# A change to a kernel

A Trainium2 kernel in Tile. Each change is traced through the code before it is run; then its result is given, and at the end why.

## The inputs

From the reference program:

~~~python
D_MODEL = 1024
BATCH = 1
SEQ = 1024
DEPTH = 1
MIX_WIDTH = D_MODEL
ATT_WIDTH = MIX_WIDTH // 2
GMLP_WIDTH = MIX_WIDTH - ATT_WIDTH
ATT_HEAD_DIM = 64
N_ATT_HEADS = ATT_WIDTH // ATT_HEAD_DIM
N_GMLP_GROUPS = 8
GMLP_GROUP_DIM = GMLP_WIDTH // N_GMLP_GROUPS
CHUNK = 128
Q_BLOCK = 128
D_FF = 2816
CONV_WIDTH = 3
EPS = 1e-6
Q_END = ATT_WIDTH
K_END = 2 * ATT_WIDTH
V_END = 3 * ATT_WIDTH
U_END = V_END + GMLP_WIDTH
G_END = U_END + GMLP_WIDTH
IN_COLS = G_END + N_ATT_HEADS
kernel_name = "fox_gmlp_convffn_hybrid"
_drawn_inputs = setup_inputs
def setup_inputs(seed: int = 0) -> dict:
    key = jax.random.key(seed)
    ks = jax.random.split(key, 16)
    f32 = jnp.float32
    x = jax.random.normal(ks[0], (BATCH, SEQ, D_MODEL), f32)
    norm_mix_g = 1.0 + 0.02 * jax.random.normal(ks[1], (DEPTH, D_MODEL), f32)
    w_in = jax.random.normal(ks[2], (DEPTH, D_MODEL, IN_COLS), f32) * D_MODEL ** -0.5
    b_forget = 2.0 + 0.5 * jax.random.normal(ks[3], (DEPTH, N_ATT_HEADS), f32)
    gmlp_norm_g = 1.0 + 0.02 * jax.random.normal(ks[4], (DEPTH, GMLP_WIDTH), f32)
    w_spatial = jax.random.normal(ks[5], (DEPTH, N_GMLP_GROUPS, CHUNK, CHUNK), f32) * CHUNK ** -0.5
    b_spatial = 1.0 + 0.1 * jax.random.normal(ks[6], (DEPTH, N_GMLP_GROUPS, CHUNK), f32)
    w_out = jax.random.normal(ks[7], (DEPTH, MIX_WIDTH, D_MODEL), f32) * MIX_WIDTH ** -0.5
    norm_ffn_g = 1.0 + 0.02 * jax.random.normal(ks[8], (DEPTH, D_MODEL), f32)
    w_up = jax.random.normal(ks[9], (DEPTH, D_MODEL, 2 * D_FF), f32) * D_MODEL ** -0.5
    conv_w = jax.random.normal(ks[10], (DEPTH, CONV_WIDTH, 2 * D_FF), f32) * CONV_WIDTH ** -0.5
    conv_b = 0.01 * jax.random.normal(ks[11], (DEPTH, 2 * D_FF), f32)
    w_down = jax.random.normal(ks[12], (DEPTH, D_FF, D_MODEL), f32) * D_FF ** -0.5
    norm_final_g = 1.0 + 0.02 * jax.random.normal(ks[13], (D_MODEL,), f32)
    return {"x": x, "norm_mix_g": norm_mix_g, "w_in": w_in, "b_forget": b_forget,
            "gmlp_norm_g": gmlp_norm_g, "w_spatial": w_spatial, "b_spatial": b_spatial,
            "w_out": w_out, "norm_ffn_g": norm_ffn_g, "w_up": w_up, "conv_w": conv_w,
            "conv_b": conv_b, "w_down": w_down, "norm_final_g": norm_final_g}
def setup_inputs(seed=0):
    import zlib
    import numpy as np
    out = dict(_drawn_inputs(seed))
    spreads = {}
    factors = {'norm_mix_g': 3.543,
     'gmlp_norm_g': 8.0,
     'norm_ffn_g': 4.552,
     'conv_b': 22.153,
     'norm_final_g': 7.537}
    for name, (base, spread) in spreads.items():
        noise = np.random.default_rng([zlib.crc32(name.encode()), seed]).standard_normal(out[name].shape)
        drawn = base * np.exp(spread * noise) if base else spread * noise
        out[name] = __import__('jax').numpy.asarray(drawn.astype(out[name].dtype))
    for name, factor in factors.items():
        out[name] = (out[name] * factor).astype(out[name].dtype)
    return out
~~~

## The kernel

This version passes the check below. Parts that the changes do not touch are left out, as marked.

~~~python
from contextlib import ExitStack
import concourse.bass as bass
import concourse.tile as tile
from concourse import mybir
from concourse.masks import make_identity
from concourse._compat import with_exitstack
F32 = mybir.dt.float32
F32R = mybir.dt.float32r
BF16 = mybir.dt.bfloat16
AF = mybir.ActivationFunctionType
ALU = mybir.AluOpType
AX = mybir.AxisListType
P = 128
EPS = 1e-6
BIG = 3.0e38
NFF = 22
FILLS = [1, 2] * 10 + [2] + [0] * 11
FCFG = ("b", 4, 4)
C_G1, C_BS, C_CW = 0, 8, 16
# ... lines 20 to 26 stand in the diff
    cst = ctx.enter_context(tc.tile_pool(name="cst", bufs=1))
    sml = ctx.enter_context(tc.tile_pool(name="sml", bufs=4))
    early = tc.alloc_tile_pool(name="early", bufs=1)
    raws = tc.alloc_tile_pool(name="raws", bufs=1, side="right")
    late = tc.alloc_tile_pool(name="late", bufs=1, side="right")
    drm = ctx.enter_context(tc.tile_pool(name="drm", bufs=1, space=bass.MemoryType.DRAM))
    FILL = FILLS
    FTAG, FB, BB = FCFG
    psa = ctx.enter_context(tc.tile_pool(name="psa", bufs=4, space=bass.MemoryType.PSUM))
    uid = [0]
# ... lines 37 to 44 stand in the diff
    def bank():
        return psa.tile([P, 512], F32, tag="b", bufs=BB, name=nm("pb"))
    def fbank():
        return psa.tile([P, 512], F32, tag=FTAG, bufs=FB, name=nm("pf"))
    def sbank():
        return psa.tile([P, 512], F32, tag="s", name=nm("ps"))
    def f32(ap):
        return ap.bitcast(F32)
    cp = cst.tile([P, C_N], F32, name="cp")
    sp.dma_start(out=cp, in_=cpk)
    g1 = cp[:, C_G1:C_G1 + 8]
    bs = cp[:, C_BS:C_BS + 8]
    eps = cst.tile([P, 1], F32, name="eps")
    one = cst.tile([P, 1], F32, name="one")
    lim = cst.tile([P, 1], F32, name="lim")
    dve.memset(eps, EPS)
    dve.memset(one, 1.0)
    dve.memset(lim, BIG)
    ident = cst.tile([P, P], F32, name="ident")
    make_identity(nc, ident)
    identb = cst.tile([P, P], BF16, name="identb")
    dve.tensor_copy(identb, ident)
    maskb = cst.tile([P, P], BF16, name="maskb")
    pool.memset(maskb, 0.0)
# ... lines 69 to 76 stand in the diff
    qd = drm.tile([8, 2, 64, 1024], F32, name="qd")
    kd = drm.tile([8, 2, 64, 1024], F32, name="kd")
    rbd = drm.tile([8, P], F32, name="rbd")
    ncd = drm.tile([8, 1024], F32, name="ncd")
    hpd = drm.tile([8, P, 1024], F32, name="hpd")
# ... lines 82 to 104 stand in the diff
            act.copy(h, src)
        elif hi_eng == "pool":
            pool.tensor_copy(h, src)
        else:
            dve.tensor_copy(h, src)
        eng = dve if lo_eng == "dve" else pool
        return eng.tensor_tensor(out=l, in0=src, in1=f32(h), op=ALU.subtract)
    gates = {}
    def behind(inst, key):
# ... lines 114 to 232 stand in the diff
        dve.tensor_scalar(out=z, in0=z, scalar1=bf_sb[:, 0:1], scalar2=None, op0=ALU.add)
        dve.scalar_tensor_tensor(out=e, in0=z, scalar=-1.0, in1=z, op0=ALU.mult, op1=ALU.max)
        act.activation(e, e, AF.Exp, scale=-1.0)
        act.activation(e, e, AF.Ln, bias=one[0:8, 0:1])
        dve.tensor_scalar(out=z, in0=z, scalar1=-1.0, scalar2=0.0, op0=ALU.mult, op1=ALU.max)
# ... lines 238 to 266 stand in the diff
                ps = bank()
                for t in range(4):
                    pe.transpose(ps[:, t * P:(t + 1) * P], ut[hf][:, t, c * P:(c + 1) * P], ident)
# ... lines 270 to 310 stand in the diff
        sp.dma_start(out=f32(B2[0:64, :]), in_=kd[h, 1])
        sp.dma_start(out=f32(B2[64:128, :]), in_=kd[h, 0])
        if hh == 0:
            attF[p] = sb("H", [P, 2, 1024])
        rs = sml.tile([P, 8], F32, tag="rs", name=nm("rs"))
        po = None
        tlow = sb("H", [P, 10 * P])
        for i in order:
# ... lines 319 to 348 left out
            for k0 in range(0, 2 * i + 2, 2):
                pt = sb("pt", [P, 2, 512], F32R)
# ... lines 351 to 375 left out
        rt = sb("t01", [8, P])
# ... lines 377 to 379 left out
        sp.dma_start(out=rsd[h], in_=rt)
        sp.dma_start(out=attF[p][hh * 64:hh * 64 + 64, 1, :],
                     in_=rsd[h].rearrange("a b -> (a b)").unsqueeze(0).to_broadcast((64, 1024)))
        if hh == 1:
            attT[p] = sb("A" if p < 2 else "G", [P, 2, 1024], F32R)
            f = attF[p]
            for o, eng in (((slice(0, 1024), pool),) if p < 3 else ((slice(0, 512), dve), (slice(512, 1024), dve))):
                eng.tensor_tensor(out=f[:, 0, o], in0=f[:, 0, o], in1=f[:, 1, o], op=ALU.mult)
                act.copy(attT[p][:, 0, o], f[:, 0, o])
                eng.tensor_tensor(out=attT[p][:, 1, o], in0=f[:, 0, o], in1=f32(attT[p][:, 0, o]), op=ALU.subtract)
    def sg_out():
        for hf in range(2):
            o = slice(hf * 512, hf * 512 + 512)
            whs = []
# ... lines 394 to 412 stand in the diff
    filler = sg_out()
    wo = []
    def wo_load():
# ... lines 416 to 424 stand in the diff
                pass
            wo_load()
        att_head(h)
    ss2 = cst.tile([P, 8], F32, name="ss2")
    early.release()
    upl = tc.alloc_tile_pool(name="upl", bufs=1, reuse_waits="tile")
    xtp = tc.alloc_tile_pool(name="xtp", bufs=1, reuse_waits="tile")
    g2b = xtp.tile([P, 1024], F32, name="g2b")
    sp.dma_start(out=g2b, in_=g2r.to_broadcast((P, 1024)))
    XB = {}
    def xb_tile(pool_, n):
        XB[n] = pool_.tile([P, 2, 4, 512], F32R, tag="x" + n, bufs=1, name="x" + n)
    for n in ("B11", "B21", "T2", "T3"):
# ... lines 438 to 441 left out
    def upw_a(i):
        wr = sb("raw", [P, 2, 512])
        sp.dma_start(out=wr, in_=wup[i, :, 2:4, :])
# ... lines 445 to 452 left out
    def upw_b(i, out):
        a11, a12 = out["ra"][:, 0, :], out["ra"][:, 1, :]
        wr = sb("raw", [P, 2, 512])
        sp.dma_start(out=wr, in_=wup[i, :, 0:2, :])
        a21, a22 = wr[:, 0, :], wr[:, 1, :]
        s = [ut_(upl, "sg", [P, 512], F32, 4) for _ in range(4)]
        pool.tensor_tensor(out=s[0], in0=a21, in1=a22, op=ALU.add)
        pool.tensor_tensor(out=s[1], in0=s[0], in1=a11, op=ALU.add)
        pool.tensor_tensor(out=s[2], in0=a21, in1=a11, op=ALU.add)
        pool.tensor_tensor(out=s[3], in0=s[1], in1=a12, op=ALU.add)
        src = {"A22": a22, "S1": s[0], "S2": s[1], "S3": s[2], "S4": s[3]}
        def split(names):
            for n in names:
                t = ut_(upr, "whb", [P, 2, 512], F32R, 6)
                behind(split_w(src[n], (t[:, 0], t[:, 1])), "sums")
                out[n] = t
            return out
        return split
    h2 = [None] * 8
# ... lines 472 to 482 stand in the diff
    def hadd(tt, hf, ps):
        o = slice(hf * 512, hf * 512 + 512)
        dve.tensor_tensor(out=h2[tt][:, o], in0=ps, in1=h2[tt][:, o], op=ALU.add)
    def norm2(tt):
        xn[tt] = ut_(xtp, "xn", [P, 1024], F32, 2)
        r = ss2[:, tt:tt + 1]
        act.activation(xn[tt], h2[tt], AF.Square, accum_out=r)
        act.activation(r, r, AF.Sqrt, bias=eps[:, 0:1], scale=1.0 / 1024)
        dve.reciprocal(r, r)
        dve.scalar_tensor_tensor(out=xn[tt], in0=h2[tt], scalar=r, in1=g2b, op0=ALU.mult, op1=ALU.mult)
        sp.dma_start(out=h2d[tt], in_=h2[tt])
    def lo_of(n, c, src):
        dve.tensor_tensor(out=XB[n][:, 1, :, c], in0=src, in1=f32(XB[n][:, 0, :, c]), op=ALU.subtract)
    def hl_of(n, c, src):
        act.copy(XB[n][:, 0, :, c], src)
        lo_of(n, c, src)
    def flip(tt):
        c = slice((tt % 4) * P, (tt % 4) * P + P)
        pp = []
        for kh in range(2):
# ... lines 503 to 513 left out
        b11, b21, b22 = (xt[n][:, :, c] for n in ("B11", "B21", "B22"))
        t3 = ut_(xtp, "t3", [P, 4, P], F32, 1)
        t2 = ut_(xtp, "t2", [P, 4, P], F32, 1)
# ... lines 517 to 524 left out
    AHEAD = 2
    WA = [upw_a(i) for i in range(AHEAD)]
    W = [WA[0][1](("A11", "A12"))]
    first = (0, 4, 1, 5)
    banks8 = {(tt, hf): (bank() if hf == 0 else sbank()) for tt in first for hf in range(2)}
    for tt in first:
        for hf in range(2):
            wmm(tt, hf, banks8[tt, hf], (0, 1, 2))
    prev = None
    for tt in (0, 4, 1, 5, 2, 6, 3, 7):
        hload(tt)
        for hf in range(2):
# ... lines 537 to 551 left out
    upr = tc.alloc_tile_pool(name="upr", bufs=1, side="right", reuse_waits="tile")
    for n in ("T1", "T4", "B22"):
        xb_tile(upr, n)
    def product(ps, w, xb, first, last):
        n = 0
        for k in range(4):
            ks = slice(k * P, (k + 1) * P)
            for wi, xi in ((0, 0), (0, 1), (1, 0)):
                pe.matmul(ps, w[:, wi, ks], xb[:, xi, k, :], start=(first and n == 0), stop=(n == 11),
                          skip_group_check=True)
                n += 1
    def psq(tag):
        return psa.tile([P, 512], F32, tag="b" if tag in "ab" else "s", bufs=4, name=nm("q" + tag))
    ahead = []
# ... lines 566 to 584 left out
    def up_a(i, w):
        qa = psq("a")
        x1 = ut_(pst_[0], "u", [P, 512], F32, 5)
# ... lines 588 to 591 left out
    def up_a2(i, w, st):
        qa, x1, ha = st
# ... lines 594 to 597 left out
        act.activation(c, h, AF.Identity, bias=cp[:, C_CB + ch:C_CB + ch + 1], scale=w[2])
# ... lines 599 to 602 left out
    def up_b(i, w, st, early_a2, nxt):
        qa, x1, ha = st
        pp = pst_[0]
        qb = psq("c" if i == 0 else "b")
        product(qb, w["S2"], XB["T2"], True, True)
        next(nxt)
        u2 = ut_(pp, "u", [P, 512], F32, 5)
        dve.tensor_tensor(out=u2, in0=qb, in1=x1, op=ALU.subtract)
        qc = psq("c")
        product(qc, w["S3"], XB["T3"], True, True)
        u3 = ut_(pp, "u", [P, 512], F32, 5)
# ... lines 614 to 616 left out
        qd_ = psq("d")
# ... lines 618 to 622 left out
        st = next(nxt)
# ... lines 624 to 650 left out
    pst_ = [tc.alloc_tile_pool(name="pst", bufs=1, reuse_waits="tile")]
    sts = []
    for i in range(AHEAD):
        x1 = ut_(pst_[0], "u", [P, 512], F32, 5)
# ... lines 655 to 660 left out
    def nxt_of(i):
        if i + 1 == NFF:
            while True:
                yield None
        if i + 1 < AHEAD:
            w, wb = W[i + 1], WB[i + 1]
            wa = lambda names: None
        else:
            w, wa = upw_a(i + 1)
            wb = upw_b(i + 1, w)
            W.append(w)
        yield None
        wa(("A11",))
        wb(("S2",))
        yield sts[i + 1] if i + 1 < AHEAD else up_a(i + 1, w)
        wa(("A12",))
        wb(("S3",))
        yield None
        wb(("S1", "A22", "S4"))
        yield None
    st = sts[0]
    for i in range(NFF):
        if i == 2:
            gates.clear()
        st = up_b(i, W[i], st, i < AHEAD, nxt_of(i))
    pst_[0].release()
    dn = tc.alloc_tile_pool(name="dn", bufs=1, reuse_waits="tile")
# ... lines 688 to 690 left out
    banks = [psa.tile([P, 512], F32, tag="b" if j < 4 else "s", bufs=4, name="k%d" % j) for j in range(8)]
# ... lines 692 to 703 left out
        sp.dma_start(out=wd[p_][:, b, :], in_=wdn[(2 * p_ + b // 2) * P:(2 * p_ + b // 2 + 1) * P, (b % 2) * 512:(b % 2) * 512 + 512])
    def dprod(xn_, wsrc, bk, first, wb=None, tail=1):
        def prep(p_):
            xr = dt_("xr", [P, 512], F32)
# ... lines 708 to 712 left out
            src = wsrc(p_)
            wh = dt_("wh", [P, 2, 512], F32R)
            split_w(src, (wh[:, 0], wh[:, 1]))
            return xh, wh
        def step(m, p_, xh, wh):
            ms = slice(m * P, (m + 1) * P)
# ... lines 719 to 721 left out
        for p_ in range(NP - tail):
            xh, wh = prep(p_)
# ... lines 724 to 731 left out
    def t1(p_):
# ... lines 733 to 735 left out
    def t2(p_):
# ... lines 737 to 739 left out
    def t3(p_):
# ... lines 741 to 747 left out
    lo, hi = slice(0, 512), slice(512, 1024)
    dprod("A11", blk(0), 0, True, 0)
    x1, x3, u2 = ([t[:, m, :] for m in range(4)] for t in big)
# ... lines 751 to 753 left out
    sp.dma_start(out=gfb, in_=gfr.to_broadcast((P, 1024)))
    for tt in range(8):
        y[tt] = dn.tile([P, 1024], F32, name="y%d" % tt)
        sp.dma_start(out=y[tt], in_=h2d[tt])
# ... lines 758 to 774 left out
        act.activation(r, r, AF.Sqrt, bias=eps[:, 0:1], scale=1.0 / 1024)
# ... lines 776 to 780 left out
        sp.dma_start(out=out[tt * P:(tt + 1) * P, :], in_=y[tt])
# ... lines 782 to 796 left out
    dprod("A22", t4, 4, False, tail=3)
    for m in range(4):
        dve.tensor_tensor(out=y[4 + m][:, lo], in0=y[4 + m][:, lo], in1=banks[4 + m], op=ALU.subtract)
        act.activation(x3[m], y[4 + m][:, lo], AF.Square, accum_out=ssf[:, 4 + m, 0:1])
        finish(4 + m, hi)
    dn.release()
    upl.release()
    upr.release()
    raws.release()
def layouts(inp):
    import numpy as np
    g = {n: np.asarray(a) for n, a in inp.items()}
# ... lines 809 to 818 stand in the diff
    col = lambda v: v.reshape(8, P).T
    cpk = np.concatenate([col(g["norm_mix_g"][0]), g["b_spatial"][0].T, cw, cb], axis=1)
    w_out = g["w_out"][0]
# ... lines 822 to 828 stand in the diff
    return {n: np.ascontiguousarray(a) for n, a in r.items()}
def kernel(**inputs):
    import numpy as np
    import concourse.bacc as bacc
    from concourse.bass_utils import run_bass_kernel_spmd
    arrays = layouts(inputs)
    nc = bacc.Bacc("TRN2", target_bir_lowering=False, num_devices=1, dynamic_dma_scratch_size=1024)
# ... lines 836 to 838 left out
    with tile.TileContext(nc) as tc:
        block_kernel(tc, **args)
    r = run_bass_kernel_spmd(nc, [arrays], core_ids=[0])
    return np.ascontiguousarray(r.results[0]["out"])[None]
~~~

## The check

Each version is built for the chip and then run in the instruction-level simulator with its race detector on. The run must end, and the outputs must be finite and agree with the reference within bounds. A version can fail by a data race, a semaphore race, a deadlock, NaN or inf, wrong values, a read of memory that it has not written, or a refusal by the build. The simulator fills memory that was never written with NaN and refuses most reads of bytes that still belong to an earlier tile. Tile gives a tile its slot at its first write; tiles of one tag take their slots in the order in which the code first writes them, while other ready work may be reordered; a deadlock over slots is found when the kernel is built. The race detector takes semaphore waits and drains, with what follows from them, as order. Queue order serves between TensorE's matmuls and transposes, except in the row-tile case below; on another engine it does not order a compute instruction's write after an earlier compute instruction's read, whatever the distance. It also counts as data races, when nothing orders them, two engines on one PSUM bank and 32-partition quadrant, reads included; two matmuls from different row tiles of one tiling mode into one bank and quadrant; and two Pool instructions in which different Q7 cores both read or both write the same 16 partitions, the cores being counted from each operand's start partition. A wait on an engine's compute instruction covers its earlier compute instructions. Most reads of SBUF or PSUM bytes last written under another tensor's name are refused, padding included.

## Change 1, to the kernel above

~~~diff
--- before.py
+++ after.py
@@ -20,7 +20,7 @@
 C_CB = C_CW + 44 * 3
 C_N = C_CB + 44
 @with_exitstack
-def block_kernel(ctx: ExitStack, tc: tile.TileContext, xT, xtok, wtm, wqk, wf, cpk, bfv,
+def block_kernel(ctx: ExitStack, tc: tile.TileContext, xT, xtok, wuv, wv, wqk, wf, cpk, bfv,
                  ggain, g2r, gfr, wsp, woa, wos, wup, wdn, out):
     nc = tc.nc
     act, dve, pool, pe, sp = nc.scalar, nc.vector, nc.gpsimd, nc.tensor, nc.sync
@@ -37,8 +37,8 @@
     def nm(s):
         uid[0] += 1
         return f"{s}_{uid[0]}"
-    BUFS = {"at": 3, "x1": 4, "x2": 4, "t3": 1, "t2": 1, "t01": 1, "pt": 3, "V": 4, "H": 4, "G": 4, "A": 2,
-            "whl": 2, "raw": 4}
+    BUFS = {"x1": 2, "x2": 2, "t3": 1, "t2": 1, "t01": 1, "V": 4, "H": 4, "wy": 2, "gg": 1,
+            "pt": 3, "G": 4, "A": 2, "whl": 4, "raw": 4}
     LATE = ("A", "G", "whl", "pt")
     def sb(tag, shape, dt=F32):
         return (raws if tag == "raw" else late if tag in LATE else early).tile(shape, dt, tag=tag, bufs=BUFS[tag], name=nm(tag))
@@ -69,8 +69,10 @@
     pool.affine_select(out=maskb, in_=maskb, pattern=[[-1, P]], compare_op=ALU.is_ge,
                        fill=BIG, base=0, channel_multiplier=1)
     bf_sb = cst.tile([8, 1], F32, name="bf_sb")
-    pad = cst.tile([P, 32], F32, name="pad")
+    pad = cst.tile([P, 24], F32, name="pad")
     dve.memset(pad, 0.0)
+    ng1 = cst.tile([P, 8], F32, name="ng1")
+    dve.tensor_scalar(out=ng1, in0=g1, scalar1=-1.0, scalar2=None, op0=ALU.mult)
     rstd1 = cst.tile([P, 8], F32, name="rstd1")
     ss1 = cst.tile([P, 8], F32, name="ss1")
     ncq = cst.tile([P, 8, 8], F32, name="ncq")
@@ -82,23 +84,6 @@
     h2d = drm.tile([8, P, 1024], F32, name="h2d")
     hx = drm.tile([NFF // 2, 7, P, 512], F32, name="hx")
     rsd = drm.tile([8, 8, P], F32, name="rsd")
-    XTAG = [("x1", "x1"), ("x1", "x1"), ("x2", "x2"), ("x2", "x2"), ("t3",), ("t2",), ("t01", "pt"), ("pt", "pt")]
-    def xtile(k):
-        if len(XTAG[k]) == 1:
-            t = sb(XTAG[k][0], [P, 2, 1024], F32R)
-            return t[:, 0, :], t[:, 1, :]
-        return tuple(sb(g, [P, 1024], F32R) for g in XTAG[k])
-    X = [None] * 8
-    def load_x(k):
-        xr = sb("raw", [P, 1024])
-        X[k] = xtile(k)
-        parts = [(0, 512), (512, 1024)] if k == 0 else [(0, 1024)]
-        for a, b in parts:
-            sp.dma_start(out=xr[:, a:b], in_=xT[k * P:(k + 1) * P, a:b])
-        for a, b in parts:
-            act.activation(X[k][0][:, a:b], xr[:, a:b], AF.Copy, scale=g1[:, k:k + 1])
-            dve.scalar_tensor_tensor(out=X[k][1][:, a:b], in0=xr[:, a:b], scalar=g1[:, k:k + 1],
-                                     in1=f32(X[k][0][:, a:b]), op0=ALU.mult, op1=ALU.subtract)
     def split_w(src, hl, hi_eng="act", lo_eng="dve"):
         h, l = hl
         if hi_eng == "act":
@@ -114,119 +99,347 @@
         if key in gates:
             tc.add_manual_dep(inst.ins, gates[key].ins.name, mybir.DependencyInfo(
                 mybir.DependencyClass.NoSync, mybir.DependencyReason.DATA), reason="order")
-    def tm_block(bi, first, evac):
-        banks = ([bank() for _ in range(BB)] + ([fbank()] if FTAG == 'f' else [])
-                 + [sbank() for _ in range(4)])
-        for kk in range(4):
-            if first:
-                load_x(2 * kk)
-            wr = sb("raw", [P, 2, 512])
-            whl = sb("whl", [P, 2, 2, 512], F32R)
-            if first and kk == 0:
-                for j in range(2):
-                    sp.dma_start(out=wr[:, j, :], in_=wtm[bi, kk, :, j, :])
-                    split_w(wr[:, j, :], (whl[:, 0, j, :], whl[:, 1, j, :]))
+    def xset(tags):
+        return [sb(t, [P, 2, 2, 512], F32R) for t in tags]
+    RAW = {n: [sb(t, [P, 2, 512]) for t in tags] for n, tags in (
+        ("x21", ("V", "V")), ("x11", ("H", "H")), ("x12", ("x1", "x2")), ("x22", ("t3", "t2")))}
+    XS = {n: xset(tags) for n, tags in (("B11", ("V", "V")), ("T2", ("H", "H")), ("B21", ("x1", "x2")))}
+    def xs(n, hl, k):
+        return XS[n][k // 2][:, hl, k % 2, :]
+    def x2(n, hl, j):
+        return XS[n][j][:, hl, :, :]
+    def gk(k, neg=False):
+        return (ng1 if neg else g1)[:, k:k + 1]
+    def xr(n, k):
+        return RAW[n][k // 2][:, k % 2, :]
+    def load_x(n, k, row, hf):
+        sp.dma_start(out=xr(n, k), in_=xT[row * P:(row + 1) * P, hf * 512:hf * 512 + 512])
+    lo, hi = slice(0, 512), slice(512, 1024)
+    RTAG = ("wy", "wy", "whl", "whl", "whl", "whl")
+    rn = [0]
+    def ring():
+        rn[0] += 1
+        return sb(RTAG[(rn[0] - 1) % 6], [P, 2, 512], F32R)
+    def psq(tag):
+        return psa.tile([P, 512], F32, tag="b" if tag in "ab" else "s", bufs=4, name=nm("q" + tag))
+    def product(ps, w, x, first):
+        n = 0
+        for k in range(4):
+            ks = slice(k * P, (k + 1) * P)
+            for wi, xi in ((0, 0), (0, 1), (1, 0)):
+                pe.matmul(ps, w[wi][:, ks], x(xi, k), start=(first and n == 0), stop=(n == 11),
+                          skip_group_check=True)
+                n += 1
+    def xop(n):
+        return lambda hl, k: xs(n, hl, k)
+    first4 = (2, 3, 0, 1)
+    qa = {i: sb("raw", [P, 2, 512]) for i in first4}
+    qkb = {}
+    def load_a(i, j):
+        sp.dma_start(out=qa[i][:, j, :], in_=wqk[i, :, 2 + j, :])
+    def load_b(i):
+        qkb[i] = sb("raw", [P, 2, 512])
+        sp.dma_start(out=qkb[i], in_=wqk[i, :, 0:2, :])
+    ah = {}
+    for i in (2, 3):
+        t = sb("A", [P, 2, 2, 512], F32R)
+        ah[i] = [(t[:, j, 0], t[:, j, 1]) for j in range(2)]
+    for i in (0, 1):
+        t = [sb("whl", [P, 2, 512], F32R) for _ in range(2)]
+        ah[i] = [(t[j][:, 0], t[j][:, 1]) for j in range(2)]
+    def own(n, src, k, row):
+        act.activation(xs(n, 0, k), src, AF.Copy, scale=gk(row))
+        dve.scalar_tensor_tensor(out=xs(n, 1, k), in0=src, scalar=gk(row), in1=f32(xs(n, 0, k)),
+                                 op0=ALU.mult, op1=ALU.subtract)
+    load_x("x11", 0, 0, 0)
+    load_a(2, 0)
+    for k in range(1, 4):
+        load_x("x11", k, k, 0)
+    for i in first4[1:]:
+        load_a(i, 0)
+    for k in range(4):
+        load_x("x21", k, 4 + k, 0)
+    for i in first4:
+        load_a(i, 1)
+    for k in range(4):
+        load_x("x12", k, k, 1)
+    for k in range(4):
+        load_x("x22", k, 4 + k, 1)
+    own("B11", xr("x11", 0), 0, 0)
+    split_w(qa[2][:, 0, :], ah[2][0])
+    for k in range(1, 4):
+        own("B11", xr("x11", k), k, k)
+    ahead = {}
+    for i in first4:
+        if i != 2:
+            split_w(qa[i][:, 0, :], ah[i][0])
+        q = psq("a" if i > 1 else "c")
+        product(q, ah[i][0], xop("B11"), True)
+        ahead[i] = [q]
+    for k in range(4):
+        own("B21", xr("x21", k), k, 4 + k)
+    for i in first4:
+        split_w(qa[i][:, 1, :], ah[i][1])
+        q = psq("a" if i > 1 else "c")
+        product(q, ah[i][1], xop("B21"), True)
+        ahead[i].append(q)
+    def flat(ap):
+        return ap.rearrange("p k t -> p (k t)")
+    def hl_of(n, j, src, eng=None):
+        act.copy(x2(n, 0, j), src)
+        (eng or dve).tensor_tensor(out=x2(n, 1, j), in0=src, in1=f32(x2(n, 0, j)), op=ALU.subtract)
+    tmp = [[sb("pt", [P, 2, 512]) for _ in range(3)] + [sb("t01", [P, 2, 512])]]
+    t = [sb("G", [P, 2, 2, 512]) for _ in range(2)]
+    tmp.append([t[0][:, 0], t[0][:, 1], t[1][:, 0], t[1][:, 1]])
+    for j in range(2):
+        t1, t2, t3, b22 = tmp[j]
+        dve.tensor_tensor(out=t1, in0=RAW["x11"][j], in1=RAW["x12"][j], op=ALU.subtract)
+        for c in range(2):
+            k = 2 * j + c
+            act.activation(b22[:, c], xr("x22", k), AF.Copy, scale=gk(4 + k))
+            dve.scalar_tensor_tensor(out=t2[:, c], in0=t1[:, c], scalar=gk(k), in1=b22[:, c], op0=ALU.mult, op1=ALU.add)
+        hl_of("T2", j, t2)
+    sums = {}
+    def qk_sums(i):
+        s = sb("A", [P, 4, 512])
+        a11, a12 = qa[i][:, 0, :], qa[i][:, 1, :]
+        a21, a22 = qkb[i][:, 0, :], qkb[i][:, 1, :]
+        pool.tensor_tensor(out=s[:, 0, :], in0=a21, in1=a22, op=ALU.add)
+        pool.tensor_tensor(out=s[:, 1, :], in0=s[:, 0, :], in1=a11, op=ALU.add)
+        pool.tensor_tensor(out=s[:, 2, :], in0=a21, in1=a11, op=ALU.add)
+        pool.tensor_tensor(out=s[:, 3, :], in0=s[:, 1, :], in1=a12, op=ALU.add)
+        sums[i] = {"S1": s[:, 0, :], "S2": s[:, 1, :], "S3": s[:, 2, :], "S4": s[:, 3, :], "A22": a22}
+    wh = {}
+    def qk_split(i, names):
+        for n in names:
+            t = ring()
+            split_w(sums[i][n], (t[:, 0], t[:, 1]))
+            wh[i, n] = (t[:, 0], t[:, 1])
+    load_b(0)
+    qk_sums(0)
+    qk_split(0, ("S2", "S3"))
+    for j in range(2):
+        t1, t2, t3, b22 = tmp[j]
+        for c in range(2):
+            k = 2 * j + c
+            dve.scalar_tensor_tensor(out=t3[:, c], in0=xr("x12", k), scalar=gk(k, True), in1=b22[:, c],
+                                     op0=ALU.mult, op1=ALU.add)
+    XS["T3"] = xset(("x1", "x2"))
+    for j in range(2):
+        hl_of("T3", j, tmp[j][2])
+    qk_split(0, ("S1",))
+    XS["T1"] = xset(("H", "H"))
+    for j in range(2):
+        for c in range(2):
+            own("T1", tmp[j][0][:, c], 2 * j + c, 2 * j + c)
+    qk_split(0, ("A22",))
+    for j in range(2):
+        t2 = tmp[j][1]
+        for c in range(2):
+            k = 2 * j + c
+            dve.scalar_tensor_tensor(out=t2[:, c], in0=xr("x21", k), scalar=gk(4 + k, True), in1=t2[:, c],
+                                     op0=ALU.mult, op1=ALU.add)
+    XS["T4"] = xset(("V", "V"))
+    for j in range(2):
+        hl_of("T4", j, tmp[j][1], pool)
+    XS["B22"] = xset(("t3", "t2"))
+    for j in range(2):
+        hl_of("B22", j, tmp[j][3])
+    load_b(1)
+    qk_split(0, ("S4",))
+    qk_sums(1)
+    for tt in range(8):
+        xa = sb("pt", [P, 1024])
+        sp.dma_start(out=xa, in_=xtok[tt * P:(tt + 1) * P, :])
+        act.activation(xa, xa, AF.Square, accum_out=ss1[:, tt:tt + 1])
+    act.activation(rstd1, ss1, AF.Sqrt, bias=eps[:, 0:1], scale=1.0 / 1024)
+    dve.reciprocal(rstd1, rstd1)
+    rb = sb("t01", [P, 1024])
+    def scale_row():
+        pst = sbank()
+        pe.transpose(pst[0:8, 0:P], rstd1, ident)
+        rbt = sb("pt", [8, P])
+        dve.tensor_copy(rbt, pst[0:8, 0:P])
+        sp.dma_start(out=rbd, in_=rbt)
+        sp.dma_start(out=rb, in_=rbd.rearrange("a b -> (a b)").unsqueeze(0).to_broadcast((P, 1024)))
+    st = {}
+    low = {}
+    def room(i):
+        st[i] = (sb("G", [P, 2, 1024]), sb("G", [P, 2, 1024]))
+    def lower(i, dst=None):
+        if dst is None:
+            dst = (st[i][1][:, 1, lo], st[i][0][:, 1, lo])
+        act.copy(dst[0], ahead[i][0])
+        dve.tensor_tensor(out=dst[1], in0=ahead[i][1], in1=dst[0], op=ALU.add)
+        low[i] = dst
+    def emit(t, dst, i, scale, src=None):
+        parts = [(t[:, 1, :], t[:, 1, :], rb)] if src is None else [
+            (t[:, 1, lo], src, rb[:, lo]), (t[:, 1, hi], t[:, 1, hi], rb[:, hi])]
+        for o, a, r in parts:
+            dve.scalar_tensor_tensor(out=o, in0=a, scalar=scale, in1=r, op0=ALU.mult, op1=ALU.mult)
+        act.copy(t[:, 0, :].bitcast(F32R), t[:, 1, :])
+        pool.tensor_tensor(out=t[:, 1, :], in0=t[:, 1, :], in1=t[:, 0, :], op=ALU.subtract)
+        for j in range(2):
+            sp.dma_start(out=dst[2 * i + j].rearrange("s d t -> d s t"), in_=t[j * 64:(j + 1) * 64])
+    def qk_step(i, nxt):
+        tq, tk = st[i]
+        qb = psq("b" if i > 1 else "c")
+        product(qb, wh[i, "S2"], xop("T2"), True)
+        next(nxt)
+        u2 = tq[:, 1, hi]
+        dve.tensor_tensor(out=u2, in0=qb, in1=low[i][0], op=ALU.subtract)
+        qc = psq("c")
+        product(qc, wh[i, "S3"], xop("T3"), True)
+        u3 = tk[:, 1, hi]
+        dve.tensor_tensor(out=u3, in0=u2, in1=qc, op=ALU.subtract)
+        next(nxt)
+        qd_ = psq("d")
+        product(qd_, wh[i, "S1"], xop("T1"), True)
+        dve.tensor_tensor(out=u3, in0=u3, in1=qd_, op=ALU.subtract)
+        product(qc, wh[i, "A22"], xop("T4"), False)
+        dve.tensor_tensor(out=tk[:, 1, lo], in0=u2, in1=qc, op=ALU.subtract)
+        next(nxt)
+        emit(tk, kd, i, 1.0)
+        product(qd_, wh[i, "S4"], xop("B22"), False)
+        dve.tensor_tensor(out=u2, in0=qd_, in1=u2, op=ALU.subtract)
+        emit(tq, qd, i, -0.125, low[i][1] if i == 1 else None)
+    ua, gb = [], []
+    def load_uv(part):
+        if part < 2:
+            t = sb("G", [P, 2, 2, 512])
+            for j in range(2):
+                sp.dma_start(out=t[:, j], in_=wuv[2 * part + j, :, 2:4, :])
+                gb.append(t[:, j])
+        else:
+            t = sb("raw", [P, 2, 512])
+            sp.dma_start(out=t, in_=wuv[part - 2, :, 0:2, :])
+            ua.append(t)
+    def nxt_of(i):
+        if i < 2:
+            qa[i + 2] = sb("raw", [P, 2, 512])
+            sp.dma_start(out=qa[i + 2], in_=wqk[i + 2, :, 2:4, :])
+            load_b(i + 2)
+            qk_split(i + 1, ("S2",))
+            if i == 0:
+                scale_row()
+            yield
+            qk_split(i + 1, ("S3", "S1"))
+            if i == 1:
+                room(2)
+                lower(2)
+            qk_sums(i + 2)
+            yield
+            qk_split(i + 1, ("A22", "S4"))
+            yield
+        elif i == 2:
+            load_uv(2)
+            load_uv(3)
+            qk_split(3, ("S2",))
+            yield
+            qk_split(3, ("S3", "S1"))
+            room(3)
+            lower(3)
+            yield
+            qk_split(3, ("A22", "S4"))
+            yield
+        else:
+            load_uv(4)
+            load_uv(5)
+            load_uv(0)
+            load_uv(1)
+            yield
+            uv_sums0()
+            yield
+            yield
+        while True:
+            yield
+    s0 = []
+    def uv_sums0():
+        for j in range(2):
+            s0.append(sb("pt", [P, 2, 512]))
+        for k in range(4):
+            pool.tensor_tensor(out=s0[k // 2][:, k % 2, :], in0=gb[k][:, 0, :], in1=gb[k][:, 1, :], op=ALU.add)
+    room(0)
+    lower(0)
+    lw = sb("gg", [P, 1024])
+    lower(1, (lw[:, lo], lw[:, hi]))
+    room(1)
+    for i in range(4):
+        qk_step(i, nxt_of(i))
+    ut = [sb("A", [P, 4, 512]) for _ in range(2)]
+    vgt = [sb("G", [P, 4, 512]) for _ in range(2)]
+    def tprod(banks, src, n, first, neg=False):
+        for k in range(4):
+            w = ring()
+            if neg:
+                act.activation(w[:, 0], src(k), AF.Copy, scale=-1.0)
+                dve.scalar_tensor_tensor(out=w[:, 1], in0=src(k), scalar=-1.0, in1=f32(w[:, 0]),
+                                         op0=ALU.mult, op1=ALU.subtract)
             else:
-                sp.dma_start(out=wr, in_=wtm[bi, kk])
-                split_w(wr, (whl[:, 0], whl[:, 1]))
-            if first:
-                load_x(2 * kk + 1)
-            for j in range(2):
-                k = 2 * kk + j
-                for tt in range(8):
-                    xs = slice(tt * P, (tt + 1) * P)
-                    pe.matmul(banks[tt], X[k][0][:, xs], whl[:, 0, j, :], start=(k == 0), stop=False)
-                    pe.matmul(banks[tt], X[k][0][:, xs], whl[:, 1, j, :], start=False, stop=False)
-                    pe.matmul(banks[tt], X[k][1][:, xs], whl[:, 0, j, :], start=False, stop=(k == 7))
-        for tt in range(8):
-            evac(tt, banks[tt])
-    def rstd_pass():
-        for c in range(4):
-            xa = sb("A", [P, 2, 1024])
-            sp.dma_start(out=xa, in_=xtok[2 * c * P:(2 * c + 2) * P, :].rearrange("(j p) d -> p j d", p=P))
-            for j in range(2):
-                tt = 2 * c + j
-                act.activation(xa[:, j, :], xa[:, j, :], AF.Square, accum_out=ss1[:, tt:tt + 1])
-        act.activation(rstd1, ss1, AF.Sqrt, bias=eps[:, 0:1], scale=1.0 / 1024)
-        dve.reciprocal(rstd1, rstd1)
-    vgt = []
-    def evac_vg(tt, ps):
-        if tt % 4 == 0:
-            vgt.append(sb("G", [P, 4, 512]))
-        act.activation(vgt[tt // 4][:, tt % 4, :], ps, AF.Gelu_apprx_tanh, scale=rstd1[:, tt:tt + 1])
-    ut = []
-    def evac_u(tt, ps):
-        if tt % 4 == 0:
-            ut.append(sb("A", [P, 4, 512]))
-        act.activation(ut[tt // 4][:, tt % 4, :], ps, AF.Gelu_apprx_tanh, scale=rstd1[:, tt:tt + 1])
-    V = []
-    def evac_v(tt, ps):
-        if tt % 2 == 0:
-            V.append(sb("V", [P, 2, 8, 2, 64], F32R))
-        v = V[tt // 2]
-        p3 = ps.rearrange("p (h d) -> p h d", h=8)
-        act.activation(v[:, tt % 2, :, 0, :], p3, AF.Copy, scale=rstd1[:, tt:tt + 1])
-        dve.scalar_tensor_tensor(out=v[:, tt % 2, :, 1, :], in0=p3, scalar=rstd1[:, tt:tt + 1],
-                                 in1=f32(v[:, tt % 2, :, 0, :]), op0=ALU.mult, op1=ALU.subtract)
-    pend = []
-    tm_block(0, True, lambda tt, ps: pend.append((tt, ps)))
-    rstd_pass()
-    for tt, ps in pend:
-        evac_vg(tt, ps)
-    vgs = [None] * 4
-    def gate_norm():
-        gms = cst.tile([P, 64], F32, name="gms")
-        gg = sb("raw", [P, 512])
-        sp.dma_start(out=gg, in_=ggain.to_broadcast((P, 512)))
-        for hf in range(2):
-            sq = sb("G", [P, 4, 512])
-            pool.tensor_tensor(out=sq, in0=vgt[hf], in1=vgt[hf], op=ALU.mult)
-            dve.tensor_reduce(out=gms[:, hf * 32:(hf + 1) * 32],
-                              in_=sq.rearrange("p t (g d) -> p (t g) d", d=64), axis=AX.X, op=ALU.add)
-        act.activation(gms, gms, AF.Sqrt, bias=eps[:, 0:1], scale=1.0 / 64)
-        dve.reciprocal(gms, gms)
-        for c in range(4):
-            vgs[c] = sb("H", [P, 2, 2, 8, 64], F32R)
-        for hf in range(2):
-            v3 = vgt[hf].rearrange("p t (g d) -> p (t g) d", d=64)
-            dve.tensor_tensor(out=v3, in0=v3,
-                              in1=gms[:, hf * 32:(hf + 1) * 32].unsqueeze(2).to_broadcast((P, 32, 64)),
-                              op=ALU.mult)
-            pool.tensor_tensor(out=vgt[hf], in0=vgt[hf], in1=gg.unsqueeze(1).to_broadcast((P, 4, 512)),
-                               op=ALU.mult)
-            for c in range(4):
-                src = vgt[hf][:, :, c * P:(c + 1) * P].rearrange("p t (g d) -> p g t d", g=2)
-                h = vgs[c][:, 0, :, hf * 4:hf * 4 + 4, :]
-                l = vgs[c][:, 1, :, hf * 4:hf * 4 + 4, :]
-                act.copy(h, src)
-                dve.tensor_tensor(out=l, in0=src, in1=f32(h), op=ALU.subtract)
-    gate_norm()
-    tm_block(1, False, evac_u)
-    rb = sb("G", [P, 1024])
-    pst = bank()
-    pe.transpose(pst[0:8, 0:P], rstd1, ident)
-    rbt = sb("raw", [8, P])
-    dve.tensor_copy(rbt, pst[0:8, 0:P])
-    sp.dma_start(out=rbd, in_=rbt)
-    sp.dma_start(out=rb, in_=rbd.rearrange("a b -> (a b)").unsqueeze(0).to_broadcast((P, 1024)))
-    tm_block(2, False, evac_v)
+                split_w(src(k), (w[:, 0], w[:, 1]))
+            for m in range(4):
+                ms = slice(m * P, (m + 1) * P)
+                for c, (xi, wi) in enumerate(((0, 0), (0, 1), (1, 0))):
+                    pe.matmul(banks[m], xs(n, xi, k)[:, ms], w[:, wi, :], start=(first and k == 0 and c == 0),
+                              stop=(k == 3 and c == 2), skip_group_check=True)
+    def gelu(t, src, tt):
+        act.activation(t, src, AF.Gelu_apprx_tanh, scale=rstd1[:, tt:tt + 1])
+    B = [bank() for _ in range(4)]
+    S = [sbank() for _ in range(4)]
+    tprod(B, lambda k: ua[k][:, 0, :], "B11", True)
+    for m in range(4):
+        act.copy(vgt[0][:, m, :], B[m])
+    for k in range(4):
+        a11, a21 = ua[k][:, 0, :], gb[k][:, 0, :]
+        pool.tensor_tensor(out=a21, in0=a21, in1=a11, op=ALU.add)
+        pool.tensor_tensor(out=a11, in0=s0[k // 2][:, k % 2, :], in1=a11, op=ALU.add)
+    tprod(S, lambda k: ua[k][:, 0, :], "T2", True)
+    tprod(B, lambda k: ua[k][:, 1, :], "B21", False)
+    for m in range(4):
+        dve.tensor_tensor(out=ut[1][:, m, :], in0=S[m], in1=vgt[0][:, m, :], op=ALU.subtract)
+    for k in range(4):
+        a12 = ua[k][:, 1, :]
+        pool.tensor_tensor(out=a12, in0=ua[k][:, 0, :], in1=a12, op=ALU.add)
+    tprod(S, lambda k: gb[k][:, 0, :], "T3", True)
+    for m in range(4):
+        gelu(ut[0][:, m, :], B[m], m)
+    tprod(B, lambda k: s0[k // 2][:, k % 2, :], "T1", True)
+    for m in range(4):
+        dve.tensor_tensor(out=vgt[1][:, m, :], in0=ut[1][:, m, :], in1=S[m], op=ALU.subtract)
+    tprod(S, lambda k: gb[k][:, 1, :], "T4", False)
+    for m in range(4):
+        dve.tensor_tensor(out=vgt[1][:, m, :], in0=vgt[1][:, m, :], in1=B[m], op=ALU.subtract)
+        gelu(vgt[1][:, m, :], vgt[1][:, m, :], 4 + m)
+    tprod(B, lambda k: ua[k][:, 1, :], "B22", False)
+    for m in range(4):
+        dve.tensor_tensor(out=vgt[0][:, m, :], in0=ut[1][:, m, :], in1=S[m], op=ALU.subtract)
+        gelu(vgt[0][:, m, :], vgt[0][:, m, :], m)
+    wvr = []
+    for k in range(4):
+        t = sb("raw", [P, 2, 512])
+        sp.dma_start(out=t, in_=wv[k])
+        wvr.append(t)
     def forget():
-        wf_sb = sb("raw", [P, 8, 8])
-        sp.dma_start(out=wf_sb, in_=wf)
+        wfa = sb("gg", [P, 16, 8])
+        sp.dma_start(out=wfa[:, 0:8, :], in_=wf)
         sp.dma_start(out=bf_sb, in_=bfv)
-        wf_hl = sb("raw", [P, 8, 64], F32R)
+        dve.tensor_tensor(out=wfa[:, 8:12, :], in0=wfa[:, 0:4, :], in1=wfa[:, 4:8, :], op=ALU.add)
+        dve.tensor_scalar(out=wfa[:, 12:16, :], in0=wfa[:, 0:4, :], scalar1=-1.0, scalar2=None, op0=ALU.mult)
+        wf_hl = sb("pt", [P, 16, 64], F32R)
         pool.memset(f32(wf_hl), 0.0)
-        dve.tensor_copy(wf_hl[:, :, 0:8], wf_sb)
-        dve.tensor_tensor(out=wf_hl[:, :, 32:40], in0=wf_sb, in1=f32(wf_hl[:, :, 0:8]), op=ALU.subtract)
-        z = sb("raw", [8, 1024])
-        e = sb("raw", [8, 1024])
+        dve.tensor_copy(wf_hl[:, :, 0:8], wfa)
+        dve.tensor_tensor(out=wf_hl[:, :, 32:40], in0=wfa, in1=f32(wf_hl[:, :, 0:8]), op=ALU.subtract)
+        z = sb("pt", [8, 1024])
+        e = sb("pt", [8, 1024])
         for hf in range(2):
             ts_ = slice(hf * 512, hf * 512 + 512)
-            ps = bank()
-            for k in range(8):
+            ps = sbank()
+            ops = ([("B11", k, k) for k in range(4)] + [("B21", k, 4 + k) for k in range(4)] if hf == 0 else
+                   [("B22", k, 8 + k) for k in range(4)] + [("T3", k, 12 + k) for k in range(4)])
+            for c, (n, k, w) in enumerate(ops):
                 for s in range(2):
-                    pe.matmul(ps[0:64, :], wf_hl[:, k, :], X[k][s][:, ts_], start=(k == 0 and s == 0),
-                              stop=(k == 7 and s == 1))
+                    pe.matmul(ps[0:64, :], wf_hl[:, w, :], xs(n, s, k), start=(c == 0 and s == 0),
+                              stop=(c == 7 and s == 1))
             act.copy(z[:, ts_], ps[32:40, :])
             dve.tensor_tensor(out=z[:, ts_], in0=ps[0:8, :], in1=z[:, ts_], op=ALU.add)
         dve.tensor_tensor(out=z, in0=z, in1=rb[0:8, :], op=ALU.mult)
@@ -238,29 +451,69 @@
         dve.tensor_tensor(out=z, in0=z, in1=e, op=ALU.add)
         dve.tensor_tensor_scan(out=e, data0=z, data1=z, initial=0.0, op0=ALU.add, op1=ALU.bypass)
         sp.dma_start(out=ncd, in_=e)
-        ps = bank()
-        for tt in range(8):
-            pe.transpose(ps[:, tt * 8:(tt + 1) * 8], e[:, tt * P:(tt + 1) * P], ident[0:8, 0:8])
-        dve.tensor_copy(ncq, ps[:, 0:64])
-    forget()
+        return e
+    vgs = [None] * 4
+    def gate_norm():
+        gms = cst.tile([P, 64], F32, name="gms")
+        gg = sb("gg", [P, 512])
+        sp.dma_start(out=gg, in_=ggain.to_broadcast((P, 512)))
+        for c in range(4):
+            vgs[c] = sb("H", [P, 2, 2, 8, 64], F32R)
+        for hf in (1, 0):
+            sq = sb("G", [P, 4, 512])
+            r = gms[:, hf * 32:(hf + 1) * 32]
+            v3 = vgt[hf].rearrange("p t (g d) -> p (t g) d", d=64)
+            pool.tensor_tensor(out=sq, in0=vgt[hf], in1=vgt[hf], op=ALU.mult)
+            dve.tensor_reduce(out=r, in_=sq.rearrange("p t (g d) -> p (t g) d", d=64), axis=AX.X, op=ALU.add)
+            act.activation(r, r, AF.Sqrt, bias=eps[:, 0:1], scale=1.0 / 64)
+            dve.reciprocal(r, r)
+            dve.tensor_tensor(out=v3, in0=v3, in1=r.unsqueeze(2).to_broadcast((P, 32, 64)), op=ALU.mult)
+            pool.tensor_tensor(out=vgt[hf], in0=vgt[hf], in1=gg.unsqueeze(1).to_broadcast((P, 4, 512)),
+                               op=ALU.mult)
+            for c in range(4):
+                src = vgt[hf][:, :, c * P:(c + 1) * P].rearrange("p t (g d) -> p g t d", g=2)
+                h = vgs[c][:, 0, :, hf * 4:hf * 4 + 4, :]
+                l = vgs[c][:, 1, :, hf * 4:hf * 4 + 4, :]
+                act.copy(h, src)
+                dve.tensor_tensor(out=l, in0=src, in1=f32(h), op=ALU.subtract)
+    ncum = forget()
+    for m in range(4):
+        dve.tensor_tensor(out=ut[1][:, m, :], in0=B[m], in1=ut[1][:, m, :], op=ALU.subtract)
+        gelu(ut[1][:, m, :], ut[1][:, m, :], 4 + m)
+    gate_norm()
+    V = []
+    def evac_v(tt, ps):
+        if tt % 2 == 0:
+            V.append(sb("V", [P, 2, 8, 2, 64], F32R))
+        v = V[tt // 2]
+        p3 = ps.rearrange("p (h d) -> p h d", h=8)
+        act.activation(v[:, tt % 2, :, 0, :], p3, AF.Copy, scale=rstd1[:, tt:tt + 1])
+        dve.scalar_tensor_tensor(out=v[:, tt % 2, :, 1, :], in0=p3, scalar=rstd1[:, tt:tt + 1],
+                                 in1=f32(v[:, tt % 2, :, 0, :]), op0=ALU.mult, op1=ALU.subtract)
+    B = [bank() for _ in range(4)]
+    tprod(B, lambda k: wvr[k][:, 0, :], "B11", True)
+    tprod(B, lambda k: wvr[k][:, 1, :], "B21", False)
+    for m in range(4):
+        evac_v(m, B[m])
     sgT = [None] * 4
     def spatial():
-        wr = sb("raw", [P, 8, P])
+        wr = sb("pt", [P, 8, P])
         sp.dma_start(out=wr, in_=wsp)
         pool.affine_select(out=wr, in_=wr, pattern=[[0, 8], [1, P]], compare_op=ALU.is_ge,
                            fill=0.0, base=0, channel_multiplier=-1)
-        ws = sb("whl", [P, 2, 8, P], F32R)
-        split_w(wr, (ws[:, 0], ws[:, 1]))
+        ws = [sb("wy", [P, 8, P], F32R) for _ in range(2)]
+        split_w(wr, ws)
         for g in range(8):
             c, j = g // 2, g % 2
             ps = bank()
-            pe.matmul(ps, ws[:, 0, g, :], vgs[c][:, 0, j], start=True, stop=False)
-            pe.matmul(ps, ws[:, 0, g, :], vgs[c][:, 1, j], start=False, stop=False)
-            pe.matmul(ps, ws[:, 1, g, :], vgs[c][:, 0, j], start=False, stop=True)
+            pe.matmul(ps, ws[0][:, g, :], vgs[c][:, 0, j], start=True, stop=False)
+            pe.matmul(ps, ws[0][:, g, :], vgs[c][:, 1, j], start=False, stop=False)
+            pe.matmul(ps, ws[1][:, g, :], vgs[c][:, 0, j], start=False, stop=True)
             for hf in range(2):
                 u3 = ut[hf][:, :, g * 64:(g + 1) * 64]
                 dve.scalar_tensor_tensor(out=u3, in0=ps[:, hf * 256:(hf + 1) * 256].rearrange("p (t d) -> p t d", d=64),
                                          scalar=bs[:, g:g + 1], in1=u3, op0=ALU.add, op1=ALU.mult)
+    def turn_sg():
         for c in range(4):
             sgT[c] = sb("G", [P, 2, 1024], F32R)
             for hf in range(2):
@@ -270,41 +523,27 @@
                 o = slice(hf * 512, hf * 512 + 512)
                 act.copy(sgT[c][:, 0, o], ps)
                 dve.tensor_tensor(out=sgT[c][:, 1, o], in0=ps, in1=f32(sgT[c][:, 0, o]), op=ALU.subtract)
-    def qk_proj(p):
-        for w in range(2):
-            wr = sb("raw", [P, 1024])
-            sp.dma_start(out=wr, in_=wqk[2 * p + w])
-            whl = sb("whl", [P, 2, 1024], F32R)
-            split_w(wr, (whl[:, 0], whl[:, 1]))
-            pss = [sbank(), sbank()]
-            for k in range(8):
-                ks = slice(k * P, (k + 1) * P)
-                for wi, xi in ((0, 0), (0, 1), (1, 0)):
-                    for hf in range(2):
-                        o = slice(hf * 512, hf * 512 + 512)
-                        pe.matmul(pss[hf], whl[:, wi, ks], X[k][xi][:, o], start=(k == 0 and wi == 0 and xi == 0),
-                                  stop=(k == 7 and wi == 1))
-            st = sb("H", [P, 2, 1024])
-            for hf in range(2):
-                o = slice(hf * 512, hf * 512 + 512)
-                dve.scalar_tensor_tensor(out=st[:, 1, o], in0=pss[hf], scalar=(-0.125 if w == 0 else 1.0),
-                                         in1=rb[:, o], op0=ALU.mult, op1=ALU.mult)
-            act.copy(st[:, 0, :].bitcast(F32R), st[:, 1, :])
-            pool.tensor_tensor(out=st[:, 1, :], in0=st[:, 1, :], in1=st[:, 0, :], op=ALU.subtract)
-            dst = qd if w == 0 else kd
-            for j in range(2):
-                sp.dma_start(out=dst[2 * p + j].rearrange("s d t -> d s t"), in_=st[j * 64:(j + 1) * 64])
-    qk_proj(0)
+    S = [sbank() for _ in range(4)]
+    tprod(S, lambda k: wvr[k][:, 0, :], "T3", True, neg=True)
+    ps = bank()
+    for tt in range(8):
+        pe.transpose(ps[:, tt * 8:(tt + 1) * 8], ncum[:, tt * P:(tt + 1) * P], ident[0:8, 0:8])
+    dve.tensor_copy(ncq, ps[:, 0:64])
     spatial()
-    for p in range(1, 4):
-        qk_proj(p)
+    for k in range(4):
+        w = wvr[k]
+        pool.tensor_tensor(out=w[:, 1, :], in0=w[:, 0, :], in1=w[:, 1, :], op=ALU.add)
+    tprod(S, lambda k: wvr[k][:, 1, :], "B22", False)
+    turn_sg()
+    for m in range(4):
+        evac_v(4 + m, S[m])
     attT = [None] * 4
     attF = [None] * 4
     TTAG = ["t01", "t01", "t2", "t3"]
     def att_head(h, order=(0, 1, 2, 3)):
         p, hh = h // 2, h % 2
-        A, B = sb("x1", [P, 1024], F32R), sb("x1", [P, 1024], F32R)
-        nck, B2 = sb("x2", [P, 1024]), sb("x2", [P, 1024], F32R)
+        ab, nb = sb("x1", [P, 2, 1024], F32R), sb("x2", [P, 2, 1024], F32R)
+        A, B, nck, B2 = ab[:, 0, :], ab[:, 1, :], f32(nb[:, 0, :]), nb[:, 1, :]
         sp.dma_start(out=f32(A), in_=qd[h].rearrange("s d t -> (s d) t"))
         sp.dma_start(out=f32(B), in_=kd[h].rearrange("s d t -> (s d) t"))
         sp.dma_start(out=nck, in_=ncd[h:h + 1, :].to_broadcast((P, 1024)))
@@ -394,19 +633,20 @@
             for kp in range(2):
                 wr = sb("raw", [P, 2, 512])
                 sp.dma_start(out=wr, in_=wos[hf, kp])
-                whl = sb("whl", [P, 2, 2, 512], F32R)
-                split_w(wr, (whl[:, 0], whl[:, 1]), "act", "pool")
-                whs.append(whl)
+                for j in range(2):
+                    w = sb("whl", [P, 2, 512], F32R)
+                    split_w(wr[:, j, :], (w[:, 0], w[:, 1]), "act", "pool")
+                    whs.append(w)
             for tt in range(8):
                 ts_ = slice(tt * P, (tt + 1) * P)
                 hs = sb("raw", [P, 512])
                 sp.dma_start(out=hs, in_=xtok[ts_, o])
                 ps = fbank()
                 for k in range(4):
-                    w = whs[k // 2]
-                    pe.matmul(ps, sgT[k][:, 0, ts_], w[:, 0, k % 2, :], start=(k == 0), stop=False)
-                    pe.matmul(ps, sgT[k][:, 0, ts_], w[:, 1, k % 2, :], start=False, stop=False)
-                    pe.matmul(ps, sgT[k][:, 1, ts_], w[:, 0, k % 2, :], start=False, stop=(k == 3))
+                    w = whs[k]
+                    pe.matmul(ps, sgT[k][:, 0, ts_], w[:, 0, :], start=(k == 0), stop=False)
+                    pe.matmul(ps, sgT[k][:, 0, ts_], w[:, 1, :], start=False, stop=False)
+                    pe.matmul(ps, sgT[k][:, 1, ts_], w[:, 0, :], start=False, stop=(k == 3))
                 dve.tensor_tensor(out=hs, in0=ps, in1=hs, op=ALU.add)
                 sp.dma_start(out=hpd[tt, :, o], in_=hs)
                 yield
@@ -416,9 +656,15 @@
         for k in range(4):
             wr = sb("raw", [P, 1024])
             sp.dma_start(out=wr, in_=woa[k])
-            whl = sb("whl" if k < 2 else "G", [P, 2, 1024], F32R)
-            split_w(wr, (whl[:, 0], whl[:, 1]), "act", "pool")
-            wo.append(whl)
+            if k < 2:
+                w = [sb("whl", [P, 2, 512], F32R) for _ in range(2)]
+                for hf in range(2):
+                    split_w(wr[:, hf * 512:hf * 512 + 512], (w[hf][:, 0], w[hf][:, 1]), "act", "pool")
+            else:
+                t = sb("G", [P, 2, 1024], F32R)
+                split_w(wr, (t[:, 0], t[:, 1]), "act", "pool")
+                w = [t[:, :, hf * 512:hf * 512 + 512] for hf in range(2)]
+            wo.append(w)
     for h in range(8):
         if h == 7:
             for _ in filler:
@@ -472,11 +718,11 @@
     xn = [None] * 8
     def wmm(tt, hf, ps, ks_):
         ts_ = slice(tt * P, (tt + 1) * P)
-        o = slice(hf * 512, hf * 512 + 512)
         for k in ks_:
-            pe.matmul(ps, attT[k][:, 0, ts_], wo[k][:, 0, o], start=(k == 0), stop=False)
-            pe.matmul(ps, attT[k][:, 0, ts_], wo[k][:, 1, o], start=False, stop=False)
-            pe.matmul(ps, attT[k][:, 1, ts_], wo[k][:, 0, o], start=False, stop=(k == 3))
+            w = wo[k][hf]
+            pe.matmul(ps, attT[k][:, 0, ts_], w[:, 0, :], start=(k == 0), stop=False)
+            pe.matmul(ps, attT[k][:, 0, ts_], w[:, 1, :], start=False, stop=False)
+            pe.matmul(ps, attT[k][:, 1, ts_], w[:, 0, :], start=False, stop=(k == 3))
     def hload(tt):
         h2[tt] = sb("pt", [P, 1024])
         sp.dma_start(out=h2[tt], in_=hpd[tt])
@@ -809,10 +1055,11 @@
     x = g["x"][0]
     w_in = g["w_in"][0]
     kp = w_in.reshape(8, P, 2568)
-    tm = np.stack([kp[:, :, 2048:2560], kp[:, :, 1536:2048], kp[:, :, 1024:1536]])
-    tm = tm.reshape(3, 4, 2, P, 512).transpose(0, 1, 3, 2, 4)
-    qk = np.stack([kp[:, :, (b % 2) * 512 + (b // 2) * P:(b % 2) * 512 + (b // 2 + 1) * P] for b in range(8)])
-    qk = qk.transpose(0, 2, 1, 3).reshape(8, P, 1024)
+    kh = w_in.reshape(2, 4, P, 2568)
+    uv = np.stack([kh[:, :, :, 1536:2048], kh[:, :, :, 2048:2560]])
+    uv = uv.transpose(2, 3, 0, 1, 4).reshape(4, P, 4, 512)
+    wv = kh[:, :, :, 1024:1536].transpose(1, 2, 0, 3)
+    qk = w_in[:, :1024].reshape(2, 4, P, 2, 4, P).transpose(4, 2, 3, 0, 1, 5)[:, :, ::-1].reshape(4, P, 4, 512)
     wf = kp[:, :, 2560:2568].transpose(1, 0, 2)
     cw = g["conv_w"][0].reshape(3, 44, P).transpose(2, 1, 0).reshape(P, 132)
     cb = g["conv_b"][0].reshape(44, P).T
@@ -822,7 +1069,7 @@
     woa = w_out[:512].reshape(4, P, 1024)
     wos = w_out[512:].reshape(2, 2, P, 2, 512).transpose(3, 0, 2, 1, 4)
     wu = g["w_up"][0].reshape(2, 4, P, 2, NFF, P).transpose(4, 2, 3, 0, 1, 5)[:, :, ::-1].reshape(NFF, P, 4, 512)
-    r = {"xT": x.T, "xtok": x, "wtm": tm, "wqk": qk, "wf": wf, "cpk": cpk,
+    r = {"xT": x.T, "xtok": x, "wuv": uv, "wv": wv, "wqk": qk, "wf": wf, "cpk": cpk,
          "bfv": g["b_forget"][0].reshape(8, 1), "ggain": g["gmlp_norm_g"][0].reshape(1, 512),
          "g2r": g["norm_ffn_g"][0].reshape(1, 1024), "gfr": g["norm_final_g"].reshape(1, 1024),
          "wsp": g["w_spatial"][0].transpose(2, 0, 1), "woa": woa, "wos": wos, "wup": wu, "wdn": g["w_down"][0]}
~~~

### Trace

**Step 1. Hunks.**
- Signature and `layouts`: `wtm` becomes `wuv`, `wv`; `wqk` becomes (4,P,4,512).
- `BUFS`: x1 and x2 go to 2, whl to 4 (smaller tiles); wy 2 and gg 1 are new; "at" is gone.
- `pad` shrinks to 24 columns; `ng1` is added.
- `xtile`, `load_x`, `tm_block` and `qk_proj` give way to quadrant operands `RAW`, `XS`, a `ring`, `product`, `qk_step` and `tprod`.
- `forget`, `gate_norm`, `spatial`, `evac_v` are reordered.
- `att_head` pairs A/B and nck/B2 in one tile. `sg_out`, `wo_load`, `wmm` use [P,2,512] weight tiles.

**Step 2. Layout of wqk and the algebra of `qk_step`.**
The transpose gives (pair, row, q/k, k-half, k, col), and `[:, :, ::-1]` puts k first. Indices 0..3 are therefore A21, A22, A11, A12, and `load_a` reads 2+j, `load_b` reads 0:2. With D = B11−B12, the code has T1=D, T2=B22+D, T3=B22−B12, T4=T2−B21, S1=A21+A22, S2=S1+A11, S3=A21+A11, S4=S2+A12.
- u2 = S2T2 − A11B11.
- u2 − S3T3 − S1T1 = A21B12 + A22B22, stored in `tk[:, 1, hi]`.
- u2 − (S3T3 + A22T4) = A21B11 + A22B21, stored in `tk[:, 1, lo]`.
- S1T1 + S4B22 − u2 = A11B12 + A12B22, stored in `tq[:, 1, hi]`.

All four quadrants agree. Gains: `own("T1", ..., 2*j+c, 2*j+c)` scales by g of the low rows, b22 uses `gk(4 + k)`, and T3 and T4 use `ng1`. T2 is split before t2 is overwritten for T4, and Tile orders that overwrite.

**Step 3. Does `low` survive?**
For pair 0, P1 sits in tk lo and C11 in tq lo. tk lo is overwritten only after u2 has read `low[i][0]`. For pair 1 both halves sit in lw, and `emit` receives `low[i][1]` as src, which fills tq lo. Pairs 2 and 3 use their own st tiles. No unwritten half reaches `emit`.

**Step 4. PSUM.**
First phase: pairs 2 and 3 take four "b" banks, 0 and 1 four "s" banks. `lower(0)` and `lower(1)` free the s banks. Step 0 takes qb, the transpose bank, qc, qd: four. In step 1, `lower(2)` frees two b banks before step 2 asks for qb as "b". The second product into qc or qd has start=False into its own bank, whose has_written bits the first product set. The Trainium skill's PSUM page says such a matmul adds there, and allows a synchronised read mid-group. `forget` takes sbank after every S has been read, while B is still held. B is renewed only after the `ut[1]` reads; S is held through `spatial` while that uses bank(). No cycle appears.

**Step 5. Ring slots.**
Numbers 1,2 are wy, 3–6 whl, 7,8 wy, and so on.
- First: S2(0), S3(0) in wy; S1(0) needs an ah[0] tile, already multiplied.
- Step 0: S3(1)=7 needs #1, used by qb; S1(1)=8 needs #2, used by qc before the second next. A22(1)=9 needs #3, S4(1)=10 needs #4; both are multiplied before the third next.
- Step 1: S2(2)=11 needs #5, S3(2)=12 needs #6, S1(2)=13 needs #7.
- Step 2: S3(3)=17 needs #11, S1(3)=18 needs #12; A22(3)=19 needs #13, S4(3)=20 needs #14.

Every predecessor's product is issued earlier in the code.

**Step 6. raw, A, G.**
raw: four qa; qkb0 and qkb1 take old qa2 and qa3, whose last readers are their second splits. New qa2 and qkb2 need qa0 (`qk_sums(0)`) and qkb0 (A22 split). qa3 and qkb3 follow alike; the four ua tiles need sums 2, 3 and A22 splits 2, 3. The four wvr tiles need ua, last read by the B22 `tprod`.
A: ah2, ah3, sums 0..3, ut. sums(2) needs S4(0), split earlier; sums(3) needs S4(1), split in step 0's third next.
G: tmp[1] twice, then st0, st1, st2, st3, gb, vgt, sq, sgT, two each except four sgT. st2 needs step 0's emits, gb needs step 2's, vgt needs step 3's, sq needs the T4 `tprod`. Each precedes.

**Step 7. Remaining tags.**
H: x11, T2, then T1 after x11's last read, then vgs after the T2 and T1 products. V: x21, B11, T4 after x21's last read; V[0], V[1] take T4's slots and V[2], V[3] take B11's after its last product. x1/x2: x12, B21, T3 after t3 has read x12. t3/t2: x22 then B22, after the b22 copies. t01: b22 then rb, first written in `scale_row` after the B22 split, and step 0's emits come later still. pt: three temporaries, eight xa, rbt, two s0, then wf_hl, z, e, and wr once wf_hl is free. gg: lw, wfa, gg in turn. Does any late reader use a replaced tile? `forget` reads B11, B21, B22, T3, all live; so do the V products.

**Step 8. u, gate, V and forget values.**
wuv is u0, u1, g0, g1. The first B is copied before A12B21 is added. The Pool sums change a21 to S3 and a11 to S2 after the first splits. vgt[1] = U2 − S3T3 − S1T1; vgt[0] = U2 − S3T3 − A22T4; ut[1] = S1T1 + S4B22 − U2. These match Step 2.
V hi: (B22−B12)(−w0) + B22(w0+w1) = B12w0 + B22w1. The lo half is direct. In `forget`, rows 8–11 are sums and 12–15 negatives, paired with B22 and T3. Correct too.

**Step 9. Space, since it is near the limit.**
early: x1 16, x2 16, t3 8, t2 8, t01 4, V 32, H 32, wy 8, gg 4 = 128 KiB. late: pt 12, G 32, A 16, whl 16 = 76. raws: 16. Sum 220 KiB = 225280 bytes. cst: 768+96+512+256+256+32+96+32+32+32+256+256+32 = 2656; rs in sml 128. Total 228064. With `dynamic_dma_scratch_size=1024`, 224 KiB less 1 KiB is 228352, leaving at most 288 bytes. The fit holds on the printed tiles; other sml tiles stand in left-out lines. The shrink of `pad` gives exactly the 32 bytes of `ng1`. Uses of `pad` or tag "at" would also be in left-out lines.

**Step 10. Attention and output.**
`ab`, `nb` hold one head in each of two slots, matching the old two heads. `f32(nb[:, 0, :])` is DMA-written before use. `wo[k][hf]` gives [P,2,512] for both branches, and `w[:, 0, :]` matches the old half. `whs[k]` follows kp, j order. whl demand is four at once; hf=1 waits for hf=0's matmuls, which are issued earlier. Pool touches only SBUF here, and no new operand puts Pool on PSUM.

**Step 11. Forecast.**
No fault was found in algebra, slots or banks. Riskiest is the C11 value held in `lw` and st tiles while others are rewritten; `emit(tq, qd, i, -0.125, low[i][1] if i == 1 else None)` closes it. What remains is the margin of at most 288 bytes, numerical cancellation, and the left-out uses. A pass is expected.

Verdict before the run: it passes the check (chance of passing: 82 in 100).

### Result

The version passed the check.

## Why change 1 passed

A near version deadlocked:

~~~text
DeadlockException: Deadlock detected!
Tile gg_66_433 (needed by I-434, InstTensorCopy from kernel.py::256) is waiting for a slot of tag 'gg' of pool 'early' (bufs=1); all of that tag's slots are held by gg_58_406.
Tile G_82_561 (needed by I-562, InstTensorCopy from kernel.py::266) is waiting for a slot of tag 'G' of pool 'late' (bufs=4); all of that tag's slots are held by G_56_402, G_57_403, G_59_409, G_60_410.
Tile qb_87_626 (needed by I-627, InstMatmult from kernel.py::126) is waiting for a slot of tag 'b' of pool 'psa' (bufs=4); all of that tag's slots are held by qa_25_169, qa_26_184, qa_29_237, qa_30_252.
[cut]
~~~

From that version to this one (the hunks that bear on the fault; 7 others are left out):

~~~diff
--- before.py
+++ after.py
@@ -253,5 +259,5 @@
         pst = sbank()
         pe.transpose(pst[0:8, 0:P], rstd1, ident)
-        rbt = sb("gg", [8, P])
+        rbt = sb("pt", [8, P])
         dve.tensor_copy(rbt, pst[0:8, 0:P])
         sp.dma_start(out=rbd, in_=rbt)
~~~

The riskiest point is the lifetime of `lw`. It fills the only slot of tag "gg", and its last reader is the `emit` of pair 1 with `low[i][1]`, which multiplies by `rb[:, lo]`. `rb` comes from `rbt` through `rbd`. The near version took `rbt = sb("gg", [8, P])`, so `rbt` waited for `lw`, `lw` for that `emit`, and that `emit` for `rb`: a cycle.

The message shows it: gg_66 waits while gg_58 holds the slot. Counting names and lines makes these `rbt` and `lw`. G_56, G_57, G_59 and G_60 are the tiles of `room(0)` and `room(1)`, whose emits also need `rb`. `lower(2)` therefore cannot write G_82, the "b" banks of `ahead` are not read, and qb_87 waits. The last two waits follow from the first.

Here `rbt = sb("pt", [8, P])` takes one of three slots. Those slots last held `xa` tiles, whose squares finish before `rstd1` exists and need nothing from `rb`. `rbt` is freed once its store has read it. The deciding rule comes from the message and the check's statement: a tile gets its slot at its first write, and a slot cycle is found at build.

The 7 other hunks between the two versions are not printed, and their separate effect is not run. The printed hunk by itself removes the wait of `rbt` for `lw`.

On a chip. No chip run of this version is shown, and a pass in the simulator leaves that open.

The trace in hindsight. The forecast was right. Step 7 comes nearest: it puts `rbt` among the "pt" tiles and lists "gg: lw, wfa, gg in turn", but never asks what `lw` waits for, so the `rb` dependency stays unclosed. Step 11 picks `lw` for its value, not its slot. Step 4's account of `lower(2)` freeing two "b" banks fits the message's third wait. Recounted, step 9's sum over the printed tiles holds: 225280 + 2656 + 128 = 228064, leaving at most 288 bytes. It rested on left-out sml lines; the pass settles fit, left-out uses of `pad` or "at", and the cancellation within this check's bounds.

To carry over. When a row or scale is built through a temporary tile in a tag with one slot, check whether the tile holding that slot is last read by an instruction that needs the same row; if so, the slot wait closes a cycle.
